# A change to a kernel

A Trainium2 kernel in raw Bass. Each change is traced through the code before it is run; then its result is given, and at the end why.

## The inputs

From the reference program:

~~~python
D_MODEL = 1024
BATCH = 1
SEQ = 256
DEPTH = 2
D_FF = 2816
CONV_K = 4
SSM_EXPAND = 2
SSM_INNER = SSM_EXPAND * D_MODEL
SSM_HEAD_DIM = 64
SSM_HEADS = SSM_INNER // SSM_HEAD_DIM
SSM_GROUPS = 4
SSM_STATE = 128
SSM_CONV_DIM = SSM_INNER + 2 * SSM_GROUPS * SSM_STATE
SSM_CHUNK = 128
DN_HEADS = 8
DN_HEAD_K = 128
DN_HEAD_V = 128
DN_K_DIM = DN_HEADS * DN_HEAD_K
DN_V_DIM = DN_HEADS * DN_HEAD_V
DN_CONV_DIM = 2 * DN_K_DIM + DN_V_DIM
DN_CHUNK = 64
IN_SPLIT_SIZES = (SSM_INNER, SSM_CONV_DIM, SSM_HEADS,
                  DN_CONV_DIM, DN_V_DIM, DN_HEADS, DN_HEADS,
                  D_MODEL, D_MODEL)
IN_DIM = sum(IN_SPLIT_SIZES)
EPS = 1e-6
CHUNK = 64
RET_HEADS = 4
RET_QK_DIM = 256
RET_V_DIM = 512
RET_QK_W = RET_HEADS * RET_QK_DIM
RET_V_W = RET_HEADS * RET_V_DIM
ROPE_THETA = 10000.0
CONV_CH = D_MODEL
CONV_WIDTH = 31
MEM_LEN = 256
X_HEADS = 4
X_HEAD_DIM = D_MODEL // X_HEADS
FFN_DIM = 2816
FFN_CONV_WIDTH = 3
IN_W = sum(IN_SPLITS)
RMS_EPS = 1e-6
def setup_inputs(seed=0):
    out = dict(first_inputs(seed))
    for name, value in second_inputs(seed + 1).items():
        if name != "x":
            out[name + "_2"] = value
    return out
def setup_inputs(seed=0):
    import zlib
    import numpy as np
    out = dict(_drawn_inputs(seed))
    spreads = {}
    factors = {'ssm_norm': 2.739,
     'dn_norm': 4.633,
     'ffn2_norm': 3.786,
     'b_gate_2': 8.0,
     'ret_gn_g_2': 6.023,
     'conv_ln_g_2': 5.057,
     'conv_ln_b_2': 5.543,
     'b_conv_out_2': 3.311,
     'norm_xattn_g_2': 8.0,
     'norm_mem_g_2': 8.0,
     'norm_ffn_g_2': 2.771,
     'ffn_dw_b_2': 4.072,
     'norm_final_g_2': 2.834}
    for name, (base, spread) in spreads.items():
        noise = np.random.default_rng([zlib.crc32(name.encode()), seed]).standard_normal(out[name].shape)
        drawn = base * np.exp(spread * noise) if base else spread * noise
        out[name] = __import__('jax').numpy.asarray(drawn.astype(out[name].dtype))
    for name, factor in factors.items():
        out[name] = (out[name] * factor).astype(out[name].dtype)
    return out
~~~

## The kernel

This version passes the check below. Parts that the changes do not touch are left out, as marked.

~~~python
from contextlib import ExitStack
from itertools import islice
import numpy as np
import concourse.bass as bass
from concourse import mybir
F32 = mybir.dt.float32
I32 = mybir.dt.int32
BF16 = mybir.dt.bfloat16
ACT = mybir.ActivationFunctionType
ALU = mybir.AluOpType
AX = mybir.AxisListType
P = 128
# ... lines 13 to 16 left out
DEPTH = 2
# ... lines 18 to 23 left out
BANK = 512
# ... lines 25 to 79 left out
def many(L, name, n, reader, first=0):
# ... lines 81 to 86 left out
class Sems:
    def __init__(self, ctx, nc):
        self.nc, self.all = nc, []
        def sem(name):
            self.all.append(ctx.enter_context(nc.semaphore(name)))
            return self.all[-1]
        self.w_loaded = [sem(f"w_loaded{i}") for i in range(RING)]
        self.w_used = sem("w_used")
# ... lines 95 to 112 left out
        self.rstd_ready = sem("rstd_ready")
# ... lines 114 to 130 left out
        self.dt_ready = sem("dt_ready")
        self.split_ready = sem("split_ready")
        self.scales_ready = sem("scales_ready")
        self.decay_ready = sem("decay_ready")
        self.mix_ready = sem("mix_ready")
        self.y_gated = sem("y_gated")
        self.squares_ready = sem("squares_ready")
        self.rnorm_ready = sem("rnorm_ready")
        self.normed = sem("normed")
        self.o_squared = sem("o_squared")
        self.beta_scaled = sem("beta_scaled")
        self.eg_ready = sem("eg_ready")
        self.masked_ready = sem("masked_ready")
        self.merge_ready = sem("merge_ready")
        self.o_gated = sem("o_gated")
        self.diag_ready = sem("diag_ready")
        self.diag_turned = sem("diag_turned")
        self.tanh_ready = sem("tanh_ready")
        self.gates_ready = sem("gates_ready")
        self.v_ready = sem("v_ready")
        self.zd_gated = sem("zd_gated")
        self.beta_stored = sem("beta_stored")
        self.beta_loaded = sem("beta_loaded")
        self.blocks_stored = sem("blocks_stored")
        self.blocks_loaded = sem("blocks_loaded")
        self.base_solved = sem("base_solved")
        self.base_stored = sem("base_stored")
        self.base_loaded = sem("base_loaded")
        self.diag_loaded = sem("diag_loaded")
        self.rotated = sem("rotated")
        self.c_normed = sem("c_normed")
        self.max_ready = sem("max_ready")
        self.probs_ready = sem("probs_ready")
        self.gate_ready = sem("gate_ready")
        self.taps_done = sem("taps_done")
        self.v_centred = sem("v_centred")
        self.squares_summed = sem("squares_summed")
        self.mem_squared = sem("mem_squared")
        self.mem_rstd = sem("mem_rstd")
        self.mem_ready = sem("mem_ready")
        self.angles_ready = sem("angles_ready")
# ... lines 172 to 177 stand in the diff
        self.hid_ready = sem("hid_ready")
        self.part_copied = sem("part_copied")
        self.h_added = sem("h_added")
    def clear(self):
        first, n = self.all[0].num, len(self.all)
        assert [s.num for s in self.all] == list(range(first, first + n))
        self.nc.gpsimd.sem_clear(range(first, first + n))
        self.nc.all_engine_barrier()
BY_SEVEN = (2, 5, 6, 9, 10)
Z_SEVEN = (1, 2, 3, 5, 6, 7)
PER1 = {"z_gated": len(Z_SEVEN), "opened": 2 + len(BY_SEVEN), "silu_ready": 2 * KF, "conv_done": 24, "features_ready": 12, "qkv_tanh": 12, "qkv_ready": 12, "z_tanh": 8, "gates_ready": 7, "base_solved": 1, "zd_gated": 4,
        "y_summed": 4, "small_by_dve": 4, "small_by_act": 5, "dt_ready": 1, "split_ready": 1,
        "scales_ready": 4, "decay_ready": 20, "mix_ready": 16, "y_gated": 16, "squares_ready": 12, "rnorm_ready": 6, "o_squared": 4, "beta_scaled": 1,
        "normed": 8, "eg_ready": 4, "masked_ready": 4, "merge_ready": 4, "o_gated": 4, "diag_ready": 1, "diag_turned": 1}
PER2 = {"silu_ready": KF, "conv_done": 1, "features_ready": 8, "small_by_dve": 1, "squares_ready": 5, "rnorm_ready": 5,
        "normed": 4, "merge_ready": 4, "tanh_ready": 8, "gates_ready": 8, "v_ready": 8, "rotated": 8, "c_normed": 8, "max_ready": 4, "probs_ready": 8,
        "gate_ready": KF, "taps_done": KF, "mem_ready": 8, "v_centred": 8, "squares_summed": 6}
def upto(L, name, n):
    return sum((PER1 if i < DEPTH else PER2).get(name, 0) for i in range(L)) + n
class Seen(dict):
    def up(self, name):
        self[name] = self.get(name, 0) + 1
        return self[name]
    def check(self, L):
        for name, n in self.items():
            if name in PER1 or name in PER2:
                assert n == upto(L + 1, name, 0), (L, name, n, upto(L + 1, name, 0))
class Lane:
    def __init__(self, e, sems, banks):
        self.e, self.sems, self.banks, self.seen = e, sems, banks, Seen()
class Tensor:
    def __init__(self, e, sems, banks, ring, xT, ones, sums, raw):
        self.e, self.sems, self.banks, self.ring, self.xT, self.ones, self.sums = e, sems, banks, ring, xT, ones, sums
        self.raw = raw
        self.whole = self.held = None
        self.used, self.next_bulk, self.next_chain = 0, 0, 0
        self.fresh = False
    def open_bulk(self, *key):
        j = BULK.at[key]
        assert j == self.next_bulk, (key, BULK.order[self.next_bulk])
        self.next_bulk += 1
# ... lines 219 to 253 left out
    def mm(self, out, lhsT, rhs, start, stop):
        ins = self.e.matmul(out, lhsT, rhs, start=start, stop=stop)
        if self.fresh:
            ins.then_inc(self.sems.w_used, 1)
# ... lines 258 to 283 left out
    def seven(self, sums, f, at, X, Y, acts, first, last, ready=None, new=False, by_token=False):
        e, sems = self.e, self.sems
# ... lines 286 to 297 left out
        def summed(n):
            e.wait_ge(sems.sum_by_pool if f in BY_POOL else sems.sum_by_dve, 4 * SUMMED[f] + n)
# ... lines 300 to 323 left out
    def opening(self, outs, done, n, again=False):
        e, sems = self.e, self.sems
# ... lines 326 to 330 left out
        for at, (m, k) in enumerate(order):
# ... lines 332 to 341 left out
    def by_seven(self, L, name, n, sums, norm=None, by_token=False, opens=True):
        e, sems = self.e, self.sems
# ... lines 344 to 350 left out
        for i in range(n) if isinstance(n, int) else n:
            X, Y = self.open_bulk(L, name, (i, 0)), self.open_bulk(L, name, (i, 1))
            if opens and norm is not None and i < OPENING[norm]:
# ... lines 354 to 357 left out
            new = norm is not None and i == (OPENING[norm] if opens else 0)
            self.seven(sums, FAST_FROM[L, name] + i, range(GROUPS), X, Y, lambda what, g: where[what](g), True, True,
                       ready if new else None, new, by_token)
    def feed_out(self, L, name, feed_name, hid):
        e, sems, th = self.e, self.sems, self.sums.th
        r = feed(L, feed_name)
        group = 0
        for j in range(PAIRS):
            X, Y = self.open_bulk(L, name, (j, 0)), self.open_bulk(L, name, (j, 1))
            k = 0
            while k < HALF:
# ... lines 369 to 380 left out
                self.seven(self.sums, FAST_FROM[L, name] + chunk, range(at, at + count), X, Y, lambda what, g: where[what](g),
# ... lines 382 to 385 left out
        e, sems = self.e, self.sems
# ... lines 387 to 395 left out
    def plain_and_seven(self, L, name, acts, sums, ready):
        e, sems = self.e, self.sems
# ... lines 398 to 411 left out
        for i in range(1, PAIRS):
            X, Y = self.open_bulk(L, name, (i, 0)), self.open_bulk(L, name, (i, 1))
            self.seven(sums, FAST_FROM[L, name] + i, range(GROUPS), X, Y, lambda what, g: where[what](g), True, True,
# ... lines 415 to 419 left out
def stream(e, sems, parts, ring, before):
    c = 0
    for dram, n in parts:
        for i in range(n):
            before(c)
            if c >= RING:
                e.wait_ge(sems.w_used, c - RING + 1)
# ... lines 427 to 433 left out
def bulk_jobs():
    spec = []
    for L in range(DEPTH):
# ... lines 437 to 445 left out
    for L in range(DEPTH, 2 * DEPTH):
        spec += both(L, "c_in", 8) + both(L, "q", 4) + both(L, "k", 4) + both(L, "v", 8)
# ... lines 448 to 454 left out
def chain_jobs():
    ss = lambda n: [(("ss", n), "act")]
    spec = ss(0)
    for L in range(DEPTH):
# ... lines 459 to 482 left out
        if L == DEPTH - 1:
# ... lines 484 to 486 left out
    for L in range(DEPTH, 2 * DEPTH):
# ... lines 488 to 492 left out
        spec += many(L, "var", 4, "act") + [((L, "c_mean", 0), "dve"), ((L, "c_var", 0), "act")]
        spec += ss(3 * L + 2)
        spec += many(L, "xs", 4, "act") + many(L, "pt", 3, "act") + many(L, "xo", 2, "act")
        spec += many(L, "pt", 1, "act", 3) + many(L, "xo", 2, "act", 2)
        spec += ss(3 * L + 3) + ss(3 * L + 4)
    return spec
BULK = Jobs(bulk_jobs(), (0, 1, 2, 3))
CHAIN = Jobs(chain_jobs(), (4, 5, 6, 7))
CHUNKS1 = 33 + 12 + 12 + 8 + 4 + 4 + 4 + 8 + 4 + 4 + 33
CHUNKS2 = 8 + 4 + 4 + 8 + 8 + 8 + 4 + 4 + 8 + 4 + 4 + 4 + 4 + 33
FEEDS = ["ffn1", "ffn2"] * DEPTH + ["up"] * DEPTH
FAST, FAST_FROM, TOKENS_FROM, PARTS_FROM = [], {}, {}, {}
def loads(c):
    return c // RING + (c % RING > 0)
def multiply_fast(L, name, at, chunks, parts, tokens, state=[0, 0], opening=0):
    FAST_FROM[L, name] = len(FAST) - opening
    FAST.extend(range(at + opening, at + chunks) if isinstance(chunks, int) else [at + i for i in chunks])
    PARTS_FROM[L, name], state[0] = state[0] - opening, state[0] + parts - opening
    if tokens:
        TOKENS_FROM[L, name], state[1] = state[1], state[1] + 4
for _L in range(DEPTH):
    multiply_fast(_L, "ffn1", _L * CHUNKS1, KF, KF, True, opening=1 + (_L == 0))
    multiply_fast(_L, "down1", _L * CHUNKS1 + KF, KF // 2, PAIRS, False)
    multiply_fast(_L, "xbc_7", _L * CHUNKS1 + 33, BY_SEVEN, len(BY_SEVEN), True)
    multiply_fast(_L, "z_7", _L * CHUNKS1 + 45, Z_SEVEN, len(Z_SEVEN), False)
    multiply_fast(_L, "z_d", _L * CHUNKS1 + 65, 4, 4, False)
    multiply_fast(_L, "gate_s", _L * CHUNKS1 + 69, 3, 3, False)
    multiply_fast(_L, "branch_d", (_L + 1) * CHUNKS1 - 33 - 2 * PAIRS, PAIRS, PAIRS, True, opening=1)
    multiply_fast(_L, "w_out", (_L + 1) * CHUNKS1 - 33 - PAIRS, PAIRS, PAIRS, True, opening=1)
    multiply_fast(_L, "ffn2", (_L + 1) * CHUNKS1 - 33, KF, KF, True, opening=1)
    multiply_fast(_L, "down2", (_L + 1) * CHUNKS1 - KF // 2, KF // 2, PAIRS, False)
for _L in range(DEPTH, 2 * DEPTH):
    _at = DEPTH * CHUNKS1 + (_L - DEPTH) * CHUNKS2
    multiply_fast(_L, "c_in", _at, 8, 8, True, opening=1 + (_L == DEPTH))
    multiply_fast(_L, "q", _at + 8, 4, 4, False)
    multiply_fast(_L, "k", _at + 12, 4, 4, False)
    multiply_fast(_L, "v", _at + 16, 8, 8, False)
    multiply_fast(_L, "g", _at + 24, 8, 8, False)
    multiply_fast(_L, "gates", _at + 32, 8, 8, False)
    multiply_fast(_L, "conv_out", _at + CHUNKS2 - 33 - 4 * PAIRS, PAIRS, PAIRS, True, opening=1)
    multiply_fast(_L, "mix_out", _at + CHUNKS2 - 33 - 3 * PAIRS, PAIRS, PAIRS, True, opening=1)
    multiply_fast(_L, "qx", _at + CHUNKS2 - 33 - 2 * PAIRS, X_HEADS, X_HEADS, True, opening=1)
# ... lines 535 to 540 stand in the diff
    return 2 * L + (name == "ffn2") if L < DEPTH else DEPTH + L
class Seven:
    def __init__(self, arena, s, tx, c, th=None):
        tiles = lambda at, n: arena[:, at:at + n * P].rearrange("p (t n) -> p t n", n=P)
        self.s = arena[:, s:s + 2 * 4 * GROUPS * P].rearrange("p (s i n) -> p s i n", s=2, i=4)
        self.tx = [tiles(tx + i * GROUPS * P, GROUPS) for i in range(4)]
        n = 2 * S + P if th is None else 3 * S + P
        c = arena[:, c:c + 2 * n].rearrange("p (s n) -> p s n", s=2)
        self.c, self.part = c[:, :, 0:2 * S].rearrange("p s (i n) -> p s i n", i=2), c[:, :, 2 * S:2 * S + P]
        if th is not None:
            self.high = c[:, :, 2 * S + P:]
            self.th = [tiles(th + i * HALF * P, HALF) for i in range(4)]
FAST_AT = 16384
TX_AT = FAST_AT + 2 * 4 * GROUPS * P
TH_AT = TX_AT + 4 * GROUPS * P
C_AT = TH_AT + 4 * HALF * P
assert C_AT + 2 * (3 * S + P) <= 30448
class First:
    def __init__(self, arena, small):
        self.at = 0
        self.arena = arena
        take = self.take
        self.qkv = take(24 * S).rearrange("p (t n) -> p t n", n=S)
        self.xbc = take(24 * S).rearrange("p (t n) -> p t n", n=S)
        self.z_s = take(16 * S).rearrange("p (t n) -> p t n", n=S)
        self.z_d = take(8 * S).rearrange("p (t n) -> p t n", n=S)
        self.gate_s = take(8 * S).rearrange("p (t n) -> p t n", n=S)
        self.gate_d = take(8 * S).rearrange("p (t n) -> p t n", n=S)
        top = self.at
        self.hid = arena[:, 0:KF * S].rearrange("p (t n) -> p t n", n=S)
        self.silu = arena[:, KF * S:(KF + 3) * S].rearrange("p (t n) -> p t n", n=S)
        self.pad = take(2 * 2 * 260).rearrange("p (s t n) -> p s t n", s=2, t=2)
        tmp = take(12 * NT * NSM)
        self.tmp = tmp.rearrange("p (i t n) -> p i t n", t=NT, n=NSM)
        self.split = tmp[:, 8 * NT * NSM:8 * NT * NSM + NT * 3 * SPREAD].rearrange("p (t i n) -> p t i n", t=NT, i=3)
        sums_at = self.at
        self.xdt = take(NT * 2048).rearrange("p (t n) -> p t n", t=NT)
        self.cbm = take(4 * 384).rearrange("p (g n) -> p g n", g=4)
        self.seg = take(3 * 768).rearrange("p (s h n) -> p s h n", s=3, h=2)
        self.seven_x = Seven(arena, sums_at, sums_at + 4096, sums_at + 6144)
        assert sums_at + 6144 + 2 * (2 * S + P) <= self.at
        self.seven_xbc = Seven(arena, 40 * S + 24 * S, 40 * S + 40 * S, sums_at + 4096)
# ... lines 583 to 585 left out
        self.seven_x.tx = self.seven_xbc.tx
        self.sq_s = take(4 * S).rearrange("p (t n) -> p t n", n=S)
        self.rn_s = take(4 * S).rearrange("p (t n) -> p t n", n=S)
        pairs = lambda: take(2 * BANK).rearrange("p (s t n) -> p s t n", s=2, t=2)
# ... lines 590 to 622 left out
        self.mtmp = arena[:, top:top + 2 * BANK].rearrange("p (s t n) -> p s t n", s=2, t=2)
# ... lines 624 to 651 left out
def norm_by_act(a, m, n, gain=None):
    e, sems, seen, bk = a.e, a.sems, a.seen, a.banks
# ... lines 654 to 679 left out
    e.activation(m.rstd, m.rstd, ACT.Exp, scale=-0.5).then_inc(sems.rstd_ready, 1)
    e.wait_ge(sems.rstd_ready, seen.up("rstd_ready"))
def norm_by_dve(v, m, n, gain):
    e, sems = v.e, v.sems
    e.wait_ge(sems.rstd_ready, n + 1)
    for k in range(KD):
        e.scalar_tensor_tensor(m.xT[:, k, :], m.hT[:, k, :], gain[:, k:k + 1], m.rstd, ALU.mult, ALU.mult).then_inc(sems.x_ready, 1)
def closing_by_dve(v, m, n, gain):
    e, sems = v.e, v.sems
    e.wait_ge(sems.rstd_ready, n + 1)
# ... lines 690 to 693 left out
for _L in range(DEPTH):
    VERSION |= {3 * _L + 1: (_L, "down1"), 3 * _L + 2: (_L, "w_out"), 3 * _L + 3: (_L, "down2")}
for _L in range(DEPTH, 2 * DEPTH):
    VERSION |= {3 * _L + 2: (_L, "mix_out"), 3 * _L + 3: (_L, "xo_out"), 3 * _L + 4: (_L, "down")}
LATE = {n: 2 if n in VERSION else 1 for n in range(CLOSE2 + 1)}
SUM_AT = {n: 9 if LATE[n] == 2 else 4 for n in range(CLOSE2)}
OPENING = {n: 1 + (n in (0, CLOSE1 + 1)) for n in range(CLOSE2)}
LATE[CLOSE1 + 1], SUM_AT[CLOSE1 + 1] = LATE[CLOSE1], SUM_AT[CLOSE1]
ADDED = {n: i + 1 for i, n in enumerate(sorted(VERSION))}
ADDS, _n = {}, 0
for _v in sorted(VERSION):
    _n -= 0 if VERSION[_v][1] in DOWN else 2
    ADDS[_v] = _n
    _n += KD
def residual_by_dve(v, m, seven, L, name, n, scale, ring):
    e, sems, seen, bk = v.e, v.sems, v.seen, v.banks
    total = m.xT[:, 0, :]
    for j in range(PAIRS):
        if j:
            if j + 1 < PAIRS:
                weights_by_dve(v, seven, ring, FAST_FROM[L, name] + j + 1)
# ... lines 715 to 727 left out
                if k > 1:
                    e.wait_ge(sems.dve_step, seen["dve_step"])
                ins = e.tensor_tensor(total, total, m.xT[:, k, :], ALU.add)
                if k < KD - 3:
                    ins.then_inc(sems.dve_step, 1)
                    seen.up("dve_step")
                else:
                    ins.then_inc(sems.squares_added, 1)
def part_by_act(a, seven, L, name, i, before=None):
    e, sems = a.e, a.sems
    e.wait_ge(sems.bulk_done, BULK.filled(L, name, (i, 0)))
    if i >= 2:
        e.wait_ge(sems.bulk_read_dve, BULK.read(L, name, (i - 2, 1)))
    elif before:
        e.wait_ge(sems.bulk_read_dve, BULK.read(L, *before))
    e.activation(seven.part[:, i % 2], a.banks[BULK.bank(L, name, (i, 0))][:, 0:P], ACT.Copy).then_inc(sems.part_copied, 1)
def opened_by_dve(v, m, L, name, low, high, i=0, rstd=None):
    e, sems, bk = v.e, v.sems, v.banks
    for dst, key in zip((low, high), ((i, 0), (i, 1))):
        e.wait_ge(sems.bulk_done, BULK.filled(L, name, key))
        e.tensor_tensor(dst, bk[BULK.bank(L, name, key)][:, 0:S], m.rstd if rstd is None else rstd, ALU.mult).then_inc(sems.bulk_read_dve, 1)
def pair_opened_by_dve(v, m, L, name, i, dst):
    e, sems, bk = v.e, v.sems, v.banks
    e.wait_ge(sems.bulk_done, BULK.filled(L, name, i))
    e.tensor_tensor(dst, bk[BULK.bank(L, name, i)].rearrange("p (t n) -> p t n", n=S),
                    m.rstd.unsqueeze(1).to_broadcast([P, 2, S]), ALU.mult).then_inc(sems.bulk_read_dve, 1)
def ffn_by_act(a, L, job, m):
    e, sems, seen = a.e, a.sems, a.seen
    r = feed(L, job)
    n = 3 * L + 2 * (job == "ffn2")
    for i in range(KF):
        if i >= OPENING[n]:
            part_by_act(a, m.seven, L, job, i)
        e.wait_ge(sems.bulk_read_dve, BULK.read(L, job, (i, 1)))
        if i >= 3:
            e.wait_ge(sems.hid_ready, KF * r + i - 2)
        e.activation(m.silu[:, i % 3, :], m.seven.c[:, i % 2, 0, :], ACT.Silu).then_inc(sems.silu_ready, 1)
        seen.up("silu_ready")
def weights_by_dve(v, seven, ring, f):
    e, sems, c = v.e, v.sems, FAST[f]
    w = ring[:, c % RING, :].rearrange("p (i n) -> p i n", i=4)
    s = seven.s[:, f % 2]
# ... lines 770 to 778 stand in the diff
def weights_by_pool(g, seven, ring, f):
    e, sems, c = g.e, g.sems, FAST[f]
    w = ring[:, c % RING, :].rearrange("p (i n) -> p i n", i=4)
    s = seven.s[:, f % 2]
    e.wait_ge(sems.w_loaded[c % RING], 16 * loads(c))
    if f >= 2:
        e.wait_ge(sems.w_used, FAST[f - 2] + 1)
    e.tensor_tensor(s[:, 0, :], w[:, 2, :], w[:, 3, :], ALU.add).then_inc(sems.sum_by_pool, 1)
    e.tensor_tensor(s[:, 2, :], w[:, 0, :], w[:, 2, :], ALU.subtract).then_inc(sems.sum_by_pool, 1)
    e.wait_ge(sems.sum_by_pool, 4 * SUMMED[f] + 1)
# ... lines 789 to 794 stand in the diff
def sums_by_dve(v, x, seven, at):
    e, sems = v.e, v.sems
    low, high, tx = x[:, 0:GROUPS, :], x[:, GROUPS:KD, :], seven.tx
    e.tensor_tensor(tx[0], low[:, :, P:S], low[:, :, 0:P], ALU.subtract).then_inc(sems.tx_by_dve, 1)
    e.wait_ge(sems.tx_by_dve, at + 1)
    e.tensor_tensor(tx[1], high[:, :, P:S], tx[0], ALU.subtract).then_inc(sems.tx_by_dve, 1)
    e.wait_ge(sems.tx_by_dve, at + 2)
    e.tensor_tensor(tx[2], high[:, :, P:S], low[:, :, P:S], ALU.subtract).then_inc(sems.tx_by_dve, 1)
    e.tensor_tensor(tx[3], high[:, :, 0:P], tx[1], ALU.subtract).then_inc(sems.tx_by_dve, 1)
def join(v, seven, L, name, i, high=None, in_place=False, to=None):
    e, sems, seen, bk = v.e, v.sems, v.seen, v.banks
    X, Y = (bk[BULK.bank(L, name, (i, b))].rearrange("p (i n) -> p i n", n=P) for b in range(2))
    c, a = seven.c[:, i % 2] if to is None else to, seven.part[:, i % 2]
    quarter = c.rearrange("p i (t n) -> p i t n", n=P)
    u, w = quarter[:, 1, 0, :], quarter[:, 1, 1, :]
    twice = lambda x: x.unsqueeze(1).to_broadcast([P, 2, P])
    e.wait_ge(sems.part_copied, PARTS_FROM[L, name] + i + 1)
    e.tensor_tensor(quarter[:, 0:2, 0, :], twice(a), X[:, 1:3, :], ALU.add).then_inc(sems.dve_step, 1)
    e.wait_ge(sems.dve_step, seen.up("dve_step"))
    e.tensor_tensor(w, u, X[:, 3, :], ALU.add).then_inc(sems.bulk_read_dve, 1)
    e.wait_ge(sems.bulk_done, BULK.filled(L, name, (i, 1)))
    e.tensor_tensor(quarter[:, 0, 1, :], u, Y[:, 1, :], ALU.add).then_inc(sems.dve_step, 1)
    e.wait_ge(sems.bulk_read_dve, BULK.read(L, name, (i, 0)))
    if in_place:
        high = c[:, 1, :]
        e.wait_ge(sems.dve_step, seen["dve_step"] + 1)
    last = (seven.high[:, i % 2] if high is None else high).rearrange("p (t n) -> p t n", n=P)
    e.tensor_tensor(last, twice(w), Y[:, 0:2, :], ALU.add).then_inc(sems.dve_step, 1)
    seen.up("dve_step")
    e.wait_ge(sems.dve_step, seen["dve_step"])
    e.tensor_tensor(quarter[:, 0, 1, :], quarter[:, 0, 1, :], Y[:, 2, :], ALU.add).then_inc(sems.bulk_read_dve, 1)
    seen.up("dve_step")
def ffn_by_dve(v, L, job, m, ring, opened=False):
    e, sems = v.e, v.sems
    r = feed(L, job)
    def hidden(i):
        e.wait_ge(sems.silu_ready, upto(L, "silu_ready", KF * (job == "ffn2") + i + 1))
        e.tensor_tensor(m.hid[:, i, :], m.silu[:, i % 3, :], m.seven.high[:, i % 2], ALU.mult).then_inc(sems.hid_ready, 1)
    n = OPENING[3 * L + 2 * (job == "ffn2")]
    for i in range(n):
        if i or not opened:
            opened_by_dve(v, m, L, job, m.seven.c[:, i, 0, :], m.seven.high[:, i], i)
        if i:
            hidden(i - 1)
    for i in range(n, KF):
        weights_by_dve(v, m.seven, ring, FAST_FROM[L, job] + i + 1)
# ... lines 841 to 843 left out
def down_by_dve(v, m, L, name, n, scale, ring, ahead=0):
    e, sems, seen = v.e, v.sems, v.seen
    total = m.xT[:, 0, :]
    for chunk in range(KF // 2):
        if ahead < chunk + 1 < KF // 2:
            weights_by_dve(v, m.seven, ring, FAST_FROM[L, name] + chunk + 1)
# ... lines 850 to 867 left out
def feed_by_pool(g, m, L, job):
    e, sems = g.e, g.sems
    r = feed(L, job)
    def hidden(k):
        low, high, th = m.hid[:, k, :], m.hid[:, HALF + k, :], [t[:, k, :] for t in m.seven.th]
        e.wait_ge(sems.hid_ready, KF * r + HALF + k + 1)
        e.tensor_tensor(th[0], low[:, P:S], low[:, 0:P], ALU.subtract).then_inc(sems.pool_step, 1)
        e.wait_ge(sems.pool_step, g.seen.up("pool_step"))
        e.tensor_tensor(th[2], high[:, P:S], low[:, P:S], ALU.subtract)
        e.tensor_tensor(th[1], high[:, P:S], th[0], ALU.subtract).then_inc(sems.pool_step, 1)
        e.wait_ge(sems.pool_step, g.seen.up("pool_step"))
        e.tensor_tensor(th[3], high[:, 0:P], th[1], ALU.subtract).then_inc(sems.th_ready, 1)
    for k in range(HALF):
        hidden(k)
def first_act(a, m, m2, L, par):
    e, sems, seen, bk = a.e, a.sems, a.seen, a.banks
# ... lines 884 to 1019 left out
    seven = m.seven_x
    for name, dst, before in (("z_d", m.z_d, None), ("gate_s", m.gate_s, "z_d")):
# ... lines 1022 to 1144 left out
    if L == DEPTH - 1:
        e.wait_ge(sems.mem_loaded, 16)
        for j in range(KD):
            e.activation(m2.memx[:, j, :], m2.mem[:, j, :], ACT.Square).then_inc(sems.mem_squared, 1)
    ffn_by_act(a, L, "ffn2", m)
    if L == DEPTH - 1:
        rotary_by_act(a, m2)
        e.preload_act_table_set(LN_EXP)
        e.wait_ge(sems.chain_done, CHAIN.filled("ss_mem", 0))
        e.activation(m2.rstd_m, bk[CHAIN.bank("ss_mem", 0)][:, 0:S], ACT.Ln, scale=1.0 / D, bias=EPS).then_inc(sems.chain_read_act, 1)
        e.wait_ge(sems.chain_read_act, CHAIN.read("ss_mem", 0))
        e.activation(m2.rstd_m, m2.rstd_m, ACT.Exp, scale=-0.5).then_inc(sems.mem_rstd, 1)
    seen.check(L)
def first_dve(v, m, m2, L, par, par_next, cst, ring, ones):
    e, sems, seen, bk = v.e, v.sems, v.seen, v.banks
# ... lines 1160 to 1168 left out
    if L:
        weights_by_dve(v, m.seven, ring, FAST_FROM[L, "ffn1"] + OPENING[3 * L])
    norm_by_dve(v, m, 3 * L, cols("ffn1_norm", 8))
    if L == 0:
        opened_by_dve(v, m, L, "ffn1", m.seven.c[:, 0, 0, :], m.seven.high[:, 0], 0)
        weights_by_dve(v, m.seven, ring, FAST_FROM[L, "ffn1"] + OPENING[3 * L])
# ... lines 1175 to 1199 left out
    ts(t(6), t(2), 1.0, None, ALU.subtract).then_inc(sems.dve_step, 1)
    e.wait_ge(sems.dve_step, seen.up("dve_step"))
    tt(t(6), t(1), t(6), ALU.subtract).then_inc(sems.dve_step, 1)
# ... lines 1203 to 1210 left out
    tt(t(4), t(0), m.sp, ALU.subtract).then_inc(sems.small_by_dve, 1)
# ... lines 1212 to 1247 left out
    def running_sums():
# ... lines 1249 to 1261 left out
        for at, of, n in ((0, 0, SSM_HEADS), (SSM_HEADS, ACOL, DN_HEADS)):
            tt(parts[2][:, :, at:at + n], m.acs[:, :, of:of + n], parts[0][:, :, at:at + n], ALU.subtract).then_inc(sems.dve_step, 1)
# ... lines 1264 to 1269 left out
        tt(parts[2], parts[2], parts[1], ALU.subtract).then_inc(sems.split_ready, 1)
# ... lines 1271 to 1307 left out
    weights_by_dve(v, m.seven_z, ring, FAST_FROM[L, "z_7"])
# ... lines 1309 to 1328 left out
    for p in range(STEPS):
        name, i = BESIDE[p]
        if p == STEPS - 1:
            weights_by_dve(v, m.seven_x, ring, FAST_FROM[L, "z_d"])
        if name == "z_s":
            if i + 1 in Z_SEVEN:
                weights_by_dve(v, m.seven_z, ring, FAST_FROM[L, "z_7"] + Z_SEVEN.index(i + 1))
# ... lines 1336 to 1368 left out
    f = FAST_FROM[L, "z_d"]
# ... lines 1370 to 1410 left out
    for i in range(4):
# ... lines 1412 to 1414 left out
        for hh in range(2):
            for t_ in range(NT):
                hd = 2 * i + hh
                ins = (ts(m.dec[:, hd, t_, :], b[:, (hh * NT + t_) * P:(hh * NT + t_ + 1) * P],
                          m.acs[:, t_, ACOL + hd:ACOL + hd + 1], 0.0, ALU.subtract, ALU.min))
# ... lines 1420 to 1441 left out
    for j in range(BASE - 1):
# ... lines 1443 to 1447 left out
        tt(x[:, below, 0:cols_], x[:, below, 0:cols_], some, ALU.subtract).then_inc(sems.dve_step, 1)
# ... lines 1449 to 1492 left out
    weights_by_dve(v, m.seven_d, ring, FAST_FROM[L, "branch_d"] + 1)
    for i in range(PAIRS):
        if i:
            if i + 1 < PAIRS:
                weights_by_dve(v, m.seven_d, ring, FAST_FROM[L, "branch_d"] + i + 1)
# ... lines 1498 to 1515 left out
    weights_by_dve(v, m.seven, ring, FAST_FROM[L, "w_out"] + 1)
    residual_by_dve(v, m, m.seven, L, "w_out", 3 * L + 2, 0.5, ring)
    weights_by_dve(v, m.seven, ring, FAST_FROM[L, "ffn2"] + 1)
# ... lines 1519 to 1521 left out
    if L == DEPTH - 1:
        rotary_by_dve(v, m2, cst)
# ... lines 1524 to 1526 left out
    if L == DEPTH - 1:
        e.wait_ge(sems.rstd_ready, CLOSE1 + 1)
        e.tensor_copy(m2.rstd_both, m.rstd).then_inc(sems.dve_step, 1)
# ... lines 1530 to 1532 left out
def first_pool(g, m, L, cst, ring):
    e, sems, seen = g.e, g.sems, g.seen
    feed_by_pool(g, m, L, "ffn1")
    for i in range(len(BY_SEVEN)):
        weights_by_pool(g, m.seven_xbc, ring, FAST_FROM[L, "xbc_7"] + i)
# ... lines 1538 to 1545 left out
def first_pe(t, m, m2, L, par, cst):
    e, sems = t.e, t.sems
# ... lines 1548 to 1592 left out
            e.matmul(bank[:, 2 * NSM:2 * NSM + 8], const("after"), la[:, 0, ACOL:NSM], start=True, stop=True).then_inc(sems.chain_done, 1)
# ... lines 1594 to 1772 left out
    if L == DEPTH - 1:
        bank = t.open_chain("ss_mem", 0)
        e.wait_ge(sems.mem_squared, KD)
        for j in range(KD):
            ins = e.matmul(bank[:, 0:S], const("ones"), m2.memx[:, j, :], start=(j == 0), stop=(j == KD - 1))
# ... lines 1778 to 1781 left out
class Second:
    def __init__(self, arena, small):
# ... lines 1784 to 1798 left out
        self.rot = take(2 * BANK).rearrange("p (s t n) -> p s t n", s=2, t=2)
# ... lines 1800 to 1819 left out
        self.seven_x = Seven(arena, 20720, 30448, 27632)
# ... lines 1821 to 1830 left out
def second_act(a, m, L, par):
    e, sems, seen, bk = a.e, a.sems, a.seen, a.banks
    col = lambda name, i=0: par[:, C2[name] + i:C2[name] + i + 1]
    pair = lambda b: b.rearrange("p (t n) -> p t n", n=S)
    norm_by_act(a, m, 3 * L + 1, None if L == DEPTH else par[:, C2["mix_norm"]:C2["mix_norm"] + KD])
    e.preload_act_table_set(SILU_TANH)
    seven = m.seven_x
    for i in range(8):
        if i >= OPENING[3 * L + 1]:
            part_by_act(a, seven, L, "c_in", i)
        e.wait_ge(sems.bulk_read_dve, BULK.read(L, "c_in", (i, 1)))
        e.activation(m.th[:, i % 2, :], m.th[:, i % 2, :], ACT.Tanh, scale=0.5).then_inc(sems.tanh_ready, 1)
        seen.up("tanh_ready")
    for i in range(4):
        part_by_act(a, seven, L, "q", i, ("c_in", (6 + i, 1)))
# ... lines 1846 to 1890 left out
    def memory_rows(n):
        for t in range(NT):
            e.wait_ge(sems.bulk_done, BULK.filled(L, "vx", (n, t)))
            b = bk[BULK.bank(L, "vx", (n, t))]
            e.activation(m.vx[:, t, n * BANK:(n + 1) * BANK], b[:, :], ACT.Copy).then_inc(sems.bulk_read_act, 1)
# ... lines 1896 to 1960 left out
def second_dve(v, m, L, par, cst, ring):
    e, sems, seen, bk = v.e, v.sems, v.seen, v.banks
# ... lines 1963 to 1968 left out
    weights_by_dve(v, m.seven_x, ring, FAST_FROM[L, "c_in"] + OPENING[3 * L + 1])
# ... lines 1970 to 1973 left out
    if L == DEPTH:
        e.wait_ge(sems.rstd_ready, 3 * L + 2)
        tt(m.rstd_both, m.rstd_both, m.rstd, ALU.mult).then_inc(sems.dve_step, 1)
        e.wait_ge(sems.dve_step, seen.up("dve_step"))
        opened_by_dve(v, m, L, "c_in", m.seven_x.c[:, 0, 0, :], m.th[:, 0, :], 0, m.rstd_both)
    norm_by_dve(v, m, 3 * L + 1, cols("mix_norm", 8))
    tokens_by_dve(v, m, m.seven_x, 3 * L + 1, TOKENS_FROM[L, "c_in"])
    if L == DEPTH:
# ... lines 1982 to 2008 left out
    f = FAST_FROM[L, "c_in"]
    n = OPENING[3 * L + 1]
    for i in range(n):
        if i or L > DEPTH:
            opened_by_dve(v, m, L, "c_in", m.seven_x.c[:, i, 0, :], m.th[:, i, :], i, m.rstd_both if L == DEPTH else None)
        if i:
            gated_c(i - 1)
    for i in range(n, 8):
        weights_by_dve(v, m.seven_x, ring, f + i + 1)
        e.wait_ge(sems.dve_step, seen["dve_step"])
        join(v, m.seven_x, L, "c_in", i, m.th[:, i % 2, :])
# ... lines 2020 to 2023 left out
    for n in range(8):
# ... lines 2025 to 2028 left out
        join(v, m.seven_x, L, name, i, in_place=True)
# ... lines 2030 to 2038 left out
        tt(dst[:, 2 * i, :], m.rot[:, 0, 0, :], m.rot[:, 1, 1, :], ALU.subtract).then_inc(sems.dve_step, 1)
# ... lines 2040 to 2042 left out
    def centred(hd):
# ... lines 2044 to 2049 left out
        for t in range(NT):
            x = m.v[:, t, hd * BANK:(hd + 1) * BANK]
            ts(x, x, mean[:, t:t + 1], None, ALU.subtract).then_inc(sems.v_centred, 1)
            seen.up("v_centred")
    f = FAST_FROM[L, "v"]
# ... lines 2055 to 2106 left out
    weights_by_dve(v, m.seven_x, ring, FAST_FROM[L, "conv_out"] + 1)
# ... lines 2108 to 2110 left out
    for i in range(PAIRS):
        if i:
            if i + 1 < PAIRS:
                weights_by_dve(v, m.seven_x, ring, FAST_FROM[L, "conv_out"] + i + 1)
# ... lines 2115 to 2136 left out
    weights_by_dve(v, m.seven_x, ring, FAST_FROM[L, "mix_out"] + 1)
    residual_by_dve(v, m, m.seven_x, L, "mix_out", 3 * L + 2, 0.5, ring)
    weights_by_dve(v, m.seven, ring, FAST_FROM[L, "qx"] + 1)
# ... lines 2140 to 2158 left out
    for i in range(1, X_HEADS):
        if i + 1 < X_HEADS:
            weights_by_dve(v, m.seven, ring, FAST_FROM[L, "qx"] + i + 1)
        join(v, m.seven, L, "qx", i, in_place=True, to=m.qx[:, 2 * i:2 * i + 2, :])
        maximum(i - 1)
        if i > 1:
            scaled_probs(i - 2)
    maximum(X_HEADS - 1)
    scaled_probs(X_HEADS - 2)
    scaled_probs(X_HEADS - 1)
    weights_by_dve(v, m.seven, ring, FAST_FROM[L, "xo_out"] + 1)
    e.wait_ge(sems.chain_read_act, CHAIN.read(L, "xo", X_HEADS - 1))
    sums_by_dve(v, m.ox, m.seven, TOKENS_FROM[L, "xo_out"])
    residual_by_dve(v, m, m.seven, L, "xo_out", 3 * L + 3, 1.0, ring)
    weights_by_dve(v, m.seven, ring, FAST_FROM[L, "up"] + 1)
    norm_by_dve(v, m, 3 * L + 3, cols("ffn_norm", 8))
    tokens_by_dve(v, m, m.seven, 3 * L + 3, TOKENS_FROM[L, "up"])
    e.memset(m.gp[:, :, 0:GPAD], 0.0).then_inc(sems.dve_step, 1)
    seen.up("dve_step")
    def taps(i):
        e.wait_ge(sems.gate_ready, upto(L, "gate_ready", i + 1))
        y = m.gy[:, i % 3, :]
        stt(y, m.gp[:, i % 2, 0:S], col("fw", FFN_CONV_W * i), y, ALU.mult, ALU.add).then_inc(sems.dve_step, 1)
        e.wait_ge(sems.dve_step, seen.up("dve_step"))
        stt(y, m.gp[:, i % 2, 1:1 + S], col("fw", FFN_CONV_W * i + 1), y, ALU.mult, ALU.add).then_inc(sems.taps_done, 1)
        seen.up("taps_done")
    def gated(i):
        e.wait_ge(sems.silu_ready, upto(L, "silu_ready", i + 1))
        tt(m.hid[:, i, :], m.gy[:, i % 3, :], m.seven.c[:, i % 2, 0, :], ALU.mult).then_inc(sems.hid_ready, 1)
    for i in range(KF):
        if i:
            weights_by_dve(v, m.seven, ring, FAST_FROM[L, "up"] + i + 1)
            join(v, m.seven, L, "up", i, m.gp[:, i % 2, GPAD:])
        else:
            opened_by_dve(v, m, L, "up", m.seven.c[:, 0, 0, :], m.gp[:, 0, GPAD:])
        taps(i)
        if i:
            gated(i - 1)
    weights_by_dve(v, m.seven, ring, FAST_FROM[L, "down"] + 1)
    gated(KF - 1)
    down_by_dve(v, m, L, "down", 3 * L + 4, 1.0, ring, ahead=1)
    if L == 2 * DEPTH - 1:
        e.wait_ge(sems.rstd_ready, CLOSE2 + 1)
        e.wait_ge(sems.raw_ready, scaled(CLOSE2) + KD)
# ... lines 2203 to 2209 stand in the diff
        e.wait_ge(sems.pool_step, seen.up("pool_step"))
# ... lines 2211 to 2216 stand in the diff
        halve(x, 2)
        last(x)
    e.wait_ge(sems.conv_done, upto(L, "conv_done", 1))
    e.tensor_tensor(m.sq_c[:, 0:4, :], m.c[:, 0:4, :], m.c[:, 4:8, :], ALU.add).then_inc(sems.pool_step, 1)
    e.wait_ge(sems.pool_step, seen.up("pool_step"))
    halve(m.sq_c, 2)
    last(m.sq_c)
    e.wait_ge(sems.squares_ready, upto(L, "squares_ready", RET_HEADS + 1))
    e.tensor_tensor(m.sq_c[:, 0:4, :], m.sq_c[:, 0:4, :], m.sq_c[:, 4:8, :], ALU.add).then_inc(sems.squares_summed, 1)
    seen.up("squares_summed")
    seen.check(L)
def second_pe(t, m, L, cst):
    e, sems = t.e, t.sems
    ident, ones = cst[:, K0["ident"]:K0["ident"] + P], cst[:, K0["ones"]:K0["ones"] + P]
    xT = m.xT
    def by_token(name, acts, n, between=None):
        out = [t.open_bulk(L, name, (n, tt)) for tt in range(NT)]
        for half in range(2):
            if half and between:
                between()
            w = t.chunk().rearrange("p (k n) -> p k n", k=4)
            for kk in range(4):
                k = 4 * half + kk
                for tt in range(NT):
                    ins = t.mm(out[tt][:, :], acts[:, k, tt * P:(tt + 1) * P], w[:, kk, :], k == 0, k == KD - 1)
                    if k == KD - 1:
                        ins.then_inc(sems.bulk_done, 1)
    t.by_seven(L, "c_in", 8, m.seven_x, 3 * L + 1)
    t.by_seven(L, "q", 4, m.seven_x)
    t.by_seven(L, "k", 4, m.seven_x)
    t.by_seven(L, "v", 8, m.seven_x, by_token=True)
    t.by_seven(L, "g", 8, m.seven_x)
    t.by_seven(L, "gates", 8, m.seven_x)
    def scores(hd):
        bank = t.open_chain(L, "scores", hd)
        e.wait_ge(sems.rotated, upto(L, "rotated", RET_HEADS + hd + 1))
        for j in range(2):
            e.matmul(bank[:, 0:S], m.k[:, 2 * hd + j, 0:P], m.q[:, 2 * hd + j, :], start=(j == 0), stop=(j == 1))
        for j in range(2):
            ins = e.matmul(bank[:, S:384], m.k[:, 2 * hd + j, P:S], m.q[:, 2 * hd + j, P:S], start=(j == 0), stop=(j == 1))
        ins.then_inc(sems.chain_done, 1)
    def sums(name, i, src):
# ... lines 2259 to 2340 left out
    if L == 2 * DEPTH - 1:
        t.square_sums(CLOSE2)
def rotary_by_act(a, m):
    e, sems = a.e, a.sems
# ... lines 2345 to 2348 left out
def rotary_by_dve(v, m, cst):
    e, sems, seen = v.e, v.sems, v.seen
# ... lines 2351 to 2364 left out
    ts(turns, turns, whole, None, ALU.subtract).then_inc(sems.dve_step, 1)
# ... lines 2366 to 2380 left out
def program(nc, hT_d, memT_d, pos_d, p1, w1, p2, w2, cst_d, dmask_d, outT):
    with ExitStack() as ctx:
# ... lines 2383 to 2392 left out
        banks = [ctx.enter_context(nc.psum_tensor(f"bank{i}", [P, BANK], F32)) for i in range(8)]
        sems = Sems(ctx, nc)
# ... lines 2395 to 2397 left out
        m2 = Second(arena, small)
        sums = Seven(arena, FAST_AT, TX_AT, C_AT, TH_AT)
        def raw(n):
            at = 48 * S if n in (3 * DEPTH + 3, 3 * DEPTH + 6) else 56 * S
            return arena[:, at:at + KD * S].rearrange("p (k n) -> p k n", n=S)
        for m in (m1, m2):
            m.hT, m.xT, m.rstd, m.seven, m.raw = hT, xT, rstd, sums, raw
        sems.clear()
        with nc.Block() as block:
            @block.sync
            def _(e):
# ... lines 2409 to 2413 left out
                def before(c):
# ... lines 2415 to 2421 left out
                    if c == CHUNKS1 + CHUNKS1 // 2:
                        e.wait_ge(sems.bulk_read_dve, BULK.read(0, "down2", (PAIRS - 1, 1)))
                        e.dma_start(pars[0][:, 0:N2], p2[0]).then_inc(sems.par_loaded[0], 16)
                    if c == 2 * CHUNKS1 - 30:
                        e.wait_ge(sems.bulk_read_dve, BULK.read(1, "w_out", (PAIRS - 1, 1)))
                        e.dma_start(m2.pos, pos_d).then_inc(sems.pos_loaded, 16)
                        e.dma_start(m2.mem, by_tile(memT_d)).then_inc(sems.mem_loaded, 16)
                        e.dma_start(m2.dmask.rearrange("p h n -> p (h n)"), dmask_d).then_inc(sems.dmask_loaded, 16)
                    if c == 2 * CHUNKS1 + CHUNKS2 // 2:
                        e.wait_ge(sems.bulk_read_dve, BULK.read(1, "down2", (PAIRS - 1, 1)))
                        e.dma_start(pars[1][:, 0:N2], p2[1]).then_inc(sems.par_loaded[1], 16)
                stream(e, sems, ((w1, 2 * CHUNKS1), (w2, 2 * CHUNKS2)), ring, before)
                for i in range(4):
                    e.wait_ge(sems.h_closed, KD + 2 * i + 2)
                    e.dma_start(by_tile(outT)[:, 2 * i:2 * i + 2, :], hT[:, 2 * i:2 * i + 2, :]).then_inc(sems.out_stored, 16)
                e.wait_ge(sems.out_stored, 64)
            @block.scalar
            def _(e):
                e.dma_start(pars[0][:, 0:KD], p1[0][:, 0:KD]).then_inc(sems.gain_loaded, 16)
                for i in range(4):
                    two = slice(2 * i, 2 * i + 2)
                    e.dma_start(hT[:, two, :], hT_d.rearrange("(k p) n -> p k n", p=P)[:, two, :]).then_inc(sems.h_loaded[i], 16)
                a = Lane(e, sems, banks)
                for L in range(DEPTH):
                    first_act(a, m1, m2, L, pars[L % 2])
                e.wait_ge(sems.gain_made, 1)
                norm_by_act(a, m1, CLOSE1, m1.both_gains)
                for L in range(DEPTH, 2 * DEPTH):
                    e.wait_ge(sems.par_loaded[L % 2], 32)
                    second_act(a, m2, L, pars[L % 2])
                norm_by_act(a, m2, CLOSE2, cst[:, K0["fin2"]:K0["fin2"] + KD])
            @block.vector
            def _(e):
                v = Lane(e, sems, banks)
                for L in range(DEPTH):
                    first_dve(v, m1, m2, L, pars[L % 2], pars[(L + 1) % 2], cst, ring, ones)
                for L in range(DEPTH, 2 * DEPTH):
                    second_dve(v, m2, L, pars[L % 2], cst, ring)
            @block.gpsimd
            def _(e):
                g = Lane(e, sems, banks)
# ... lines 2463 to 2469 stand in the diff
                t = Tensor(e, sems, banks, ring, xT, ones, sums, raw)
                for L in range(DEPTH):
                    first_pe(t, m1, m2, L, pars[L % 2], cst)
                for L in range(DEPTH, 2 * DEPTH):
                    second_pe(t, m2, L, cst)
                assert t.used == 2 * (CHUNKS1 + CHUNKS2) * TILES, t.used
                assert t.next_bulk == len(BULK.order) and t.next_chain == len(CHAIN.order)
def by_columns(w):
    n = w.shape[1]
    return w.reshape(KD, P, n // 256, 2, P).transpose(2, 1, 3, 0, 4).reshape(-1, P, SLOT)
def by_pairs(w):
    n = w.shape[1] // 2
    return w.reshape(KD, P, 2, n // P, P).transpose(3, 1, 2, 0, 4).reshape(-1, P, SLOT)
def by_features(w):
    k = w.shape[0] // P
    tiles = w.reshape(k, P, KD, P).transpose(2, 0, 1, 3).reshape(-1, TILES, P, P)
    return tiles.transpose(0, 2, 1, 3).reshape(-1, P, SLOT)
def by_sevens(w):
    t = w.reshape(2, HALF, P, PAIRS, 2, P).transpose(3, 1, 4, 0, 2, 5).reshape(-1, GROUPS, 4, P, P)
    return t.transpose(0, 3, 2, 1, 4).reshape(-1, P, SLOT)
def per_feature(v):
    if v.ndim == 1:
        return v.reshape(-1, P).T
    return v.reshape(v.shape[0], -1, P).transpose(2, 1, 0).reshape(P, -1)
def on_all(v):
    return np.broadcast_to(v.reshape(1, -1), (P, v.size))
def constants(fin1, fin2):
    i = np.arange(P)
    out = np.zeros((P, NK), np.float32)
    def put(name, v):
        out[:, K0[name]:K0[name] + v.shape[1]] = v
    upto = (i[:, None] <= i[None, :]).astype(np.float32)
    put("ident", np.eye(P, dtype=np.float32))
    put("ones", np.ones((P, P), np.float32))
    put("upto", upto)
    put("after", (i[:, None] > i[None, :]).astype(np.float32))
    put("causal", np.concatenate([upto, np.ones((P, P), np.float32), upto], 1))
    eye = np.eye(BASE, dtype=np.float32)
    put("eye", np.concatenate([np.tile(eye[:, odd::2].reshape(1, -1), (HALF_P, 1)) for odd in range(2)]))
    put("pick", ((i[:, None] % SPREAD == i[None, :SPREAD]) & (i[:, None] < 3 * SPREAD)).astype(np.float32))
    put("inv_freq", (np.float32(1) / np.float32(10000) ** (np.arange(0, 256, 2, dtype=np.float32) / np.float32(256)))[:, None])
    put("fin1", per_feature(fin1))
# ... lines 2512 to 2539 left out
def by_token_columns(w):
    return w.reshape(2, 4, P, -1, BANK).transpose(3, 0, 2, 1, 4).reshape(-1, P, SLOT)
def pack_second(a, l):
    w = a["w_in_2"][l]
    q, k, v, g, c_in, gates = (w[:, i:j] for i, j in ((0, 1024), (1024, 2048), (2048, 4096), (4096, 6144), (6144, 8192),
# ... lines 2545 to 2547 left out
    chunks = [by_pairs(c_in), by_columns(q), by_columns(k), by_columns(v), by_columns(g), by_columns(gates),
# ... lines 2549 to 2554 left out
def kernel(**inputs):
# ... lines 2556 to 2558 left out
    first = [pack_first(a, l) for l in range(DEPTH)]
    second = [pack_second(a, l) for l in range(DEPTH)]
    arrays = {
        "hT_d": a["x"][0].T, "memT_d": a["mem_2"][0].T, "pos_d": on_all(a["positions_2"].astype(np.int32)),
        "p1": np.stack([p for _, p in first]), "w1": np.concatenate([w for w, _ in first]),
        "p2": np.stack([p for _, p in second]), "w2": np.concatenate([w for w, _ in second]),
# ... lines 2565 to 2573 left out
~~~

## The check

Each version is built for the chip and then run in the instruction-level simulator with its race detector on. The run must end, and the outputs must be finite and agree with the reference within bounds. A version can fail by a data race, a semaphore race, a deadlock, NaN or inf, wrong values, a read of memory that it has not written, or a refusal by the build. The simulator fills memory that was never written with NaN and refuses most reads of bytes that still belong to an earlier tile.

## Change 1, to the kernel above

~~~diff
--- before.py
+++ after.py
@@ -172,6 +172,7 @@
         self.rotary_ready = sem("rotary_ready")
         self.sum_by_dve = sem("sum_by_dve")
         self.sum_by_pool = sem("sum_by_pool")
+        self.first_summed = sem("first_summed")
         self.tx_by_dve = sem("tx_by_dve")
         self.th_ready = sem("th_ready")
         self.pool_step = sem("pool_step")
@@ -535,6 +536,8 @@
     multiply_fast(_L, "xo_out", _at + CHUNKS2 - 33 - PAIRS, PAIRS, PAIRS, True, opening=1)
     multiply_fast(_L, "up", _at + CHUNKS2 - 33, KF, KF, True, opening=1)
     multiply_fast(_L, "down", _at + CHUNKS2 - KF // 2, KF // 2, PAIRS, False)
+BY_DMA = {FAST_FROM[_L, "c_in"] + _i: 0 for _L in range(DEPTH, 2 * DEPTH) for _i in range(1 + (_L == DEPTH), 40)}
+BY_DMA = {_f: 32 * (_n + 1) for _n, _f in enumerate(BY_DMA)}
 BY_POOL = {FAST_FROM[_L, "xbc_7"] + _i for _L in range(DEPTH) for _i in range(len(BY_SEVEN))}
 SUMMED = [sum((_g in BY_POOL) == (_f in BY_POOL) for _g in range(_f)) for _f in range(len(FAST))]
 def feed(L, name):
@@ -770,9 +773,13 @@
     e.wait_ge(sems.w_loaded[c % RING], 16 * loads(c))
     if f >= 2:
         e.wait_ge(sems.w_used, FAST[f - 2] + 1)
-    e.tensor_tensor(s[:, 0, :], w[:, 2, :], w[:, 3, :], ALU.add).then_inc(sems.sum_by_dve, 1)
-    e.tensor_tensor(s[:, 2, :], w[:, 0, :], w[:, 2, :], ALU.subtract).then_inc(sems.sum_by_dve, 1)
-    e.wait_ge(sems.sum_by_dve, 4 * SUMMED[f] + 1)
+    if f in BY_DMA:
+        e.tensor_tensor(s[:, 2, :], w[:, 0, :], w[:, 2, :], ALU.subtract).then_inc(sems.sum_by_dve, 2)
+        e.wait_ge(sems.first_summed, BY_DMA[f])
+    else:
+        e.tensor_tensor(s[:, 0, :], w[:, 2, :], w[:, 3, :], ALU.add).then_inc(sems.sum_by_dve, 1)
+        e.tensor_tensor(s[:, 2, :], w[:, 0, :], w[:, 2, :], ALU.subtract).then_inc(sems.sum_by_dve, 1)
+        e.wait_ge(sems.sum_by_dve, 4 * SUMMED[f] + 1)
     e.tensor_tensor(s[:, 1, :], s[:, 0, :], w[:, 0, :], ALU.subtract).then_inc(sems.sum_by_dve, 1)
     e.wait_ge(sems.sum_by_dve, 4 * SUMMED[f] + 3)
     e.tensor_tensor(s[:, 3, :], w[:, 1, :], s[:, 1, :], ALU.subtract).then_inc(sems.sum_by_dve, 1)
@@ -789,6 +796,13 @@
     e.tensor_tensor(s[:, 1, :], s[:, 0, :], w[:, 0, :], ALU.subtract).then_inc(sems.sum_by_pool, 1)
     e.wait_ge(sems.sum_by_pool, 4 * SUMMED[f] + 3)
     e.tensor_tensor(s[:, 3, :], w[:, 1, :], s[:, 1, :], ALU.subtract).then_inc(sems.sum_by_pool, 1)
+def first_sum_by_dma(g, seven, w, f):
+    e, sems, c = g.e, g.sems, FAST[f] - DEPTH * CHUNKS1
+    s = seven.s[:, f % 2, 0, :]
+    e.wait_ge(sems.w_used, FAST[f - 2] + 1)
+    e.dma_start(s, w[c][:, 2 * BANK:3 * BANK]).then_inc(sems.first_summed, 16)
+    e.wait_ge(sems.first_summed, BY_DMA[f] - 16)
+    e.dma_start(s, w[c][:, 3 * BANK:4 * BANK], accum_op=ALU.add).then_inc(sems.first_summed, 16)
 def tokens_by_dve(v, m, seven, n, at):
     v.e.wait_ge(v.sems.x_ready, scaled(n) + KD)
     sums_by_dve(v, m.xT, seven, at)
@@ -2203,7 +2217,7 @@
         for k in range(0, KD, 2):
             tt(m.hT[:, k:k + 2, :], m.raw(CLOSE2)[:, k:k + 2, :], m.rstd.unsqueeze(1).to_broadcast([P, 2, S]), ALU.mult).then_inc(sems.h_closed, 2)
     seen.check(L)
-def second_pool(g, m, L):
+def second_pool(g, m, L, w):
     e, sems, seen = g.e, g.sems, g.seen
     def halve(x, n):
         e.tensor_tensor(x[:, 0:n, :], x[:, 0:n, :], x[:, n:2 * n, :], ALU.add).then_inc(sems.pool_step, 1)
@@ -2211,6 +2225,9 @@
     def last(x):
         e.tensor_tensor(x[:, 0, :], x[:, 0, :], x[:, 1, :], ALU.add).then_inc(sems.squares_summed, 1)
         seen.up("squares_summed")
+    e.wait_ge(sems.rstd_ready, 3 * L + 2)
+    for i in range(OPENING[3 * L + 1], 40):
+        first_sum_by_dma(g, m.seven_x, w, FAST_FROM[L, "c_in"] + i)
     for hd in range(RET_HEADS):
         e.wait_ge(sems.squares_ready, upto(L, "squares_ready", hd + 1))
         x = m.sq_o[:, 4 * hd:4 * hd + 4, :]
@@ -2463,7 +2480,7 @@
                 for L in range(DEPTH):
                     first_pool(g, m1, L, cst, ring)
                 for L in range(DEPTH, 2 * DEPTH):
-                    second_pool(g, m2, L)
+                    second_pool(g, m2, L, w2)
                     feed_by_pool(g, m2, L, "up")
             @block.tensor
             def _(e):
~~~

### Trace

1. The diff, hunk by hunk.
 - `Sems`: adds `first_summed`, one semaphore, inside the contiguous list that `clear` covers.
 - `BY_DMA`: a dict from fast index f to 32 * (n + 1), for `c_in` through `gates` of both second layers.
 - `weights_by_dve`: for f in `BY_DMA` the s0 add disappears, the s2 subtract increments `sum_by_dve` by 2, and a wait on `first_summed` precedes s1.
 - `first_sum_by_dma`: two Pool-queue DMAs into `seven.s[:, f % 2, 0, :]`, the second accumulating, each adding 16 to `first_summed`.
 - `second_pool`: takes `w`, waits on `rstd_ready`, then issues the DMA pairs.
 - The call passes `w2`.

2. Do the keys of `BY_DMA` match the fast indices? For L = 2, `multiply_fast(_L, "c_in", _at, 8, 8, True, opening=1 + (_L == DEPTH))` appends chunks _at+2 to _at+7 and sets FAST_FROM to len - 2, so i = 2 names _at+2. Then q, k, v, g and gates append 4 + 4 + 8 + 8 + 8 = 32. The range therefore runs from i = 2 to 39, 38 entries, and FAST[f] = _at + i. L = 3 has opening 1 and 39 entries. The dict keeps insertion order, so values are 32, 64, ..., 32 * 38 = 1216, then 1248 up to 2464. Pool issues in that same order.

3. Is the DRAM slice right? `c = FAST[f] - DEPTH * CHUNKS1` gives 2 for the first job and CHUNKS2 + 1 for the first of L = 3. `w2` is streamed after 2 * CHUNKS1 chunks of `w1`, so these match the ring contents. Columns 2*BANK to 3*BANK are w[:, 2, :] and the next 512 are w[:, 3, :], given the ring view with four parts. Both come from the queue on which the Trainium skill (DMA: Bandwidth & Descriptors) permits accumulation. The source dtype is declared in an omitted line.

4. The accumulate inside one job. The first DMA raises `first_summed` by 16, then Pool waits for `BY_DMA[f] - 16`. For n = 0 that is 16, for n = 1 it is 48, for the last 2448. Before job n issues its second DMA, exactly 2n + 1 DMAs have been issued, with a total of 16 * (2n + 1) = 32n + 16. The wait thus needs every increment issued so far. The read-modify-write is ordered after the copy.

5. Does the count of `sum_by_dve` stay intact? A `BY_DMA` job adds 2 + 1 + 1 = 4, so `4 * SUMMED[f]` holds for later jobs. The DVE wait for + 3 needs s2's 2 and s1's 1.

6. Does PE see s0 finished? `summed(n)` waits on `sum_by_dve >= 4 * SUMMED[f] + n`, and no hunk adds a `first_summed` wait to PE. n = 1 or 2 is now met by s2 alone, before DVE's wait on the DMA; n = 3 or 4 follows it. Which n guards s0 is in lines 300 to 323, left out. This remains a possible data race, undecided.

7. Is slot reuse guarded? Job f waits `w_used >= FAST[f - 2] + 1`, the same bound DVE uses for its own writes to that slot. For the first job, f - 2 lies in `down2`, and the new `rstd_ready >= 3 * L + 2` = 8 adds a guard, because `seven_x.s` at 20720..24816 overlaps the `tx` area at 20480 and `th` at 22528 of `sums`. Norm 7 follows norm 6, which follows the last `down2` results. Feed work for `up` sits behind `second_pool` on Pool's own queue.

8. Can DVE hang? At `weights_by_dve(v, m.seven_x, ring, FAST_FROM[L, "c_in"] + OPENING[3 * L + 1])` it now blocks on `first_summed`, which needs norm 7's `rstd_ready`. `m2.rstd_both` is copied earlier, in `first_dve`. Whether norm 7 needs any DVE work after that weights call depends on omitted lines; nothing printed closes a cycle. In the other direction, the square sums on Pool now queue behind the weights, but the printed PE order puts all `by_seven` calls through `gates` before the score chain, so PE does not need those sums earlier.

9. Can DVE's wait on `first_summed` be met by the wrong increments? Take the first two jobs of L = 2, n = 0 and n = 1, with fast indices f and f + 1. Pool issues A0 (copy, slot f % 2), waits for 16, issues B0 (accumulate), then enters job n = 1. The only wait there before A1 is `e.wait_ge(sems.w_used, FAST[f - 1] + 1)`. FAST[f - 1] is the last fast chunk of `down2`, long consumed. A1 is therefore issued with B0 still in flight, with no wait on B0.

10. DVE waits for 32. After A0 the value is 16; B0 contributes 16 single steps and A1 another 16. With B0 at 8 and A1 at 8 the value is 32, while half of B0's engines have not landed. The same skill page states that the completion of two DMAs on one queue is not ordered, and warns that two DMAs in flight sharing a semaphore let a wait pass early; it advises one semaphore per in-flight slot. B0 and A1 share `first_summed`.

11. A middle trip, n = 10: DVE waits for 352. A10 is ordered, since Pool waited for 336. A11 waits `w_used` for the chunk of job n = 9, which PE can finish without job n = 10's sum. B10 and A11 are again unordered, and 352 is reachable from 336 by a mixture. The last job of a layer, n = 37, has no successor on Pool until L = 3, which waits for a much later `rstd_ready`; only that one is clean.

12. Does another line close it? Pool's wait for 48 comes after A1 is issued, too late. The `w_used` wait concerns jobs f - 1 and older. DVE has no second condition on B0. The consequence would be s1 read from an incomplete s0, and the wait itself is ambiguous from the first pair.

13. Weighing. The early-met wait on `first_summed` is exposed by the first pair of jobs on every schedule, because A1's condition is already true when B0 is issued. The PE path to s0 in step 6 is a possible companion, resting on hidden lines and reported as a data race if it comes first. The accumulate order, indices and counts hold. The forecast is a semaphore race at DVE's first `first_summed` wait.

Verdict before the run: it fails with a semaphore race (chance of passing: 9 in 100).

### Result

The version failed with a semaphore race.

~~~text
SemaphoreRace: DVE (I-9210) waits for semaphore $191 first_summed >= 32, which can be met by Pool (I-14551) (incremented it to 16), Pool (I-14553) (incremented it to 32) and also by Pool (I-14551) (incremented it to 16), Pool (I-14555) (incremented it to 48): on hardware the wait may pass after either.
~~~

## Trying a fix

Steps 9 and 10 found it: DVE waits for 32, Pool I-14553 is the first accumulate, and Pool I-14555 is the next job's copy. Pool must wait for `BY_DMA[f]` before another copy. Step 6's early `sum_by_dve` count is mended by moving DVE's wait above the subtract.

~~~diff
--- before.py
+++ after.py
@@ -775,6 +775,6 @@
         e.wait_ge(sems.w_used, FAST[f - 2] + 1)
     if f in BY_DMA:
+        e.wait_ge(sems.first_summed, BY_DMA[f])
         e.tensor_tensor(s[:, 2, :], w[:, 0, :], w[:, 2, :], ALU.subtract).then_inc(sems.sum_by_dve, 2)
-        e.wait_ge(sems.first_summed, BY_DMA[f])
     else:
         e.tensor_tensor(s[:, 0, :], w[:, 2, :], w[:, 3, :], ALU.add).then_inc(sems.sum_by_dve, 1)
@@ -804,4 +804,5 @@
     e.wait_ge(sems.first_summed, BY_DMA[f] - 16)
     e.dma_start(s, w[c][:, 3 * BANK:4 * BANK], accum_op=ALU.add).then_inc(sems.first_summed, 16)
+    e.wait_ge(sems.first_summed, BY_DMA[f])
 def tokens_by_dve(v, m, seven, n, at):
     v.e.wait_ge(v.sems.x_ready, scaled(n) + KD)
~~~

Each later copy now follows the accumulate counted by DVE's wait, so its increments cannot stand in for missing ones. Any `sum_by_dve` count seen by PE for the job also follows the finished first sum. Totals stay 32 and 4 per job, and the new Pool wait needs only DMAs already issued. Left-out lines may still hide a cycle through norm 10, an overlap in the arena or a dtype mismatch, but the pair order and counts look sound. Chance of passing: 75 in 100.

The patched version passed the check.

The pass confirms that waiting for `BY_DMA[f]` before the next copy removes the ambiguity; the patched version was not run on a chip. It cures the fault but gives up the overlap of an accumulate with the next job's copy. "Pool must wait" is too strong: separate semaphores for copies and for each slot's accumulates would also do. Moving DVE's wait guesses at left-out lines of `seven`, was not tested alone, and orders the subtract after the first sum, which it does not read.

## Why change 1 failed

The deciding rule stands in the Trainium skill (DMA: Bandwidth & Descriptors): each of 16 engines posts its own +1, and two DMAs in flight on one semaphore can let a wait pass early. Before the change DVE made `s[:, 0, :]` itself and waited on its own `sum_by_dve` count. A chip is exposed too: DVE could build `s[:, 1, :]` from an incomplete `s[:, 0, :]` (not run); the page reports stale data on trn2 from such sharing.

The trace in hindsight. Steps 9 and 10 decided it.

Step 11 is false in "only that one is clean". `BY_DMA` has 38 + 39 = 77 jobs, so n = 76 is also the last of its layer and has no successor; n = 37 and n = 76 are both clean.

Step 6 rested on left-out lines of `seven`. The patched version moves DVE's wait ahead of the job's first `sum_by_dve` increment, so its pass does not show whether the failing version had a second fault there. Step 8 also rested on left-out lines; the passing run shows no simulator deadlock, even with DVE's wait one instruction earlier and one more wait per job on Pool.

To carry over. When work moves to DMAs that share one counting semaphore, check at each consumer's wait whether any DMA on that semaphore that the wait does not count can be issued before the counted ones are known complete; issue order on one queue does not close this.
